# A change to a kernel

A Trainium2 kernel in Tile. Each change is traced through the code before it is run; then its result is given, and at the end why.

## The inputs

From the reference program:

~~~python
D_MODEL = 2048
BATCH = 1
SEQ = 256
DEPTH = 1
DEC_BATCH = 8
DEC_SEQ = 4
PAST_LEN = 2048
PAGE_SIZE = 128
D_MIX = D_MODEL
CONV_CH = D_MIX // 2
HGRN_WIDTH = D_MIX - CONV_CH
CONV_WIDTH = 31
HGRN_HEAD_K = 128
HGRN_HEAD_V = 128
HGRN_HEADS = HGRN_WIDTH // HGRN_HEAD_K
HGRN_CHUNK = 64
N_GROUPS = 4
EXPERTS_PER_GROUP = 8
N_EXPERTS = N_GROUPS * EXPERTS_PER_GROUP
TOP_K_IN_GROUP = 2
D_EXPERT = D_MODEL // 4
EPS = 1e-6
IN_COLS = 2 * CONV_CH + 2 * HGRN_HEADS * HGRN_HEAD_K + 2 * HGRN_HEADS * HGRN_HEAD_V
kernel_name = "hybrid_conformerconv_hgrn2_hmoe_step"
_drawn_inputs = setup_inputs
def setup_inputs(seed: int = 0) -> dict:
    key = jax.random.key(seed)
    ks = jax.random.split(key, 24)
    def nrm(k, shape, scale):
        return jax.random.normal(k, shape, jnp.float32) * scale
    return {
        'x_prompt': nrm(ks[0], (BATCH, SEQ, D_MODEL), 1.0),
        'x_sample': nrm(ks[1], (DEC_BATCH, DEC_SEQ, D_MODEL), 1.0),
        'state_conv': nrm(ks[2], (DEPTH, DEC_BATCH, CONV_WIDTH - 1, CONV_CH), 0.5),
        'state_hgrn': nrm(ks[3], (DEPTH, DEC_BATCH, HGRN_HEADS, HGRN_HEAD_K, HGRN_HEAD_V), 0.1),
        'norm_mix': 1.0 + nrm(ks[4], (DEPTH, D_MODEL), 0.02),
        'w_in': nrm(ks[5], (DEPTH, D_MODEL, IN_COLS), D_MODEL ** -0.5),
        'w_dw': nrm(ks[6], (DEPTH, CONV_WIDTH, CONV_CH), CONV_WIDTH ** -0.5),
        'b_dw': nrm(ks[7], (DEPTH, CONV_CH), 0.02),
        'ln_conv_g': 1.0 + nrm(ks[8], (DEPTH, CONV_CH), 0.02),
        'ln_conv_b': nrm(ks[9], (DEPTH, CONV_CH), 0.02),
        'lb_logits': nrm(ks[10], (DEPTH + 1, HGRN_HEADS * HGRN_HEAD_K), 0.5),
        'hgrn_norm_g': 1.0 + nrm(ks[11], (DEPTH, HGRN_HEAD_V), 0.02),
        'w_out': nrm(ks[12], (DEPTH, D_MIX, D_MODEL), D_MIX ** -0.5),
        'norm_ffn': 1.0 + nrm(ks[13], (DEPTH, D_MODEL), 0.02),
        'w_router_group': nrm(ks[14], (DEPTH, D_MODEL, N_GROUPS), D_MODEL ** -0.5),
        'b_router_group': nrm(ks[15], (DEPTH, N_GROUPS), 0.01),
        'w_router_expert': nrm(ks[16], (DEPTH, D_MODEL, N_EXPERTS), D_MODEL ** -0.5),
        'b_router_expert': nrm(ks[17], (DEPTH, N_EXPERTS), 0.01),
        'w_exp_gate': nrm(ks[18], (DEPTH, N_EXPERTS, D_MODEL, D_EXPERT), D_MODEL ** -0.5),
        'w_exp_up': nrm(ks[19], (DEPTH, N_EXPERTS, D_MODEL, D_EXPERT), D_MODEL ** -0.5),
        'w_exp_down': nrm(ks[20], (DEPTH, N_EXPERTS, D_EXPERT, D_MODEL), D_EXPERT ** -0.5),
        'norm_final': 1.0 + nrm(ks[21], (D_MODEL,), 0.02),
    }
def setup_inputs(seed=0):
    import zlib
    import numpy as np
    out = dict(_drawn_inputs(seed))
    spreads = {}
    factors = {'hgrn_norm_g': 13.645,
     'b_router_group': 200.0,
     'b_router_expert': 15.128,
     'norm_final': 20.909,
     'b_dw': 3.614,
     'ln_conv_g': 11.065,
     'ln_conv_b': 5.492,
     'norm_ffn': 4.046}
    for name, (base, spread) in spreads.items():
        noise = np.random.default_rng([zlib.crc32(name.encode()), seed]).standard_normal(out[name].shape)
        drawn = base * np.exp(spread * noise) if base else spread * noise
        out[name] = __import__('jax').numpy.asarray(drawn.astype(out[name].dtype))
    for name, factor in factors.items():
        out[name] = (out[name] * factor).astype(out[name].dtype)
    return out
~~~

## The kernel

This version passes the check below. Parts that the changes do not touch are left out, as marked.

~~~python
from contextlib import ExitStack, nullcontext
import numpy as np
import concourse.bass as bass
import concourse.tile as tile
from concourse import mybir
from concourse._compat import with_exitstack
F32 = mybir.dt.float32
F32R = mybir.dt.float32r
BF16 = mybir.dt.bfloat16
I32 = mybir.dt.int32
AF = mybir.ActivationFunctionType
ALU = mybir.AluOpType
AX = mybir.AxisListType
PSUM = bass.MemoryType.PSUM
D = 2048
KT = 16
NP = 256
NS = 32
N = NP + NS
TT = 96
NT = 3
CW = 31
NE = 32
FE = 512
CAP = 64
EXB = 2048
XPAIRS = 4
PS0 = dict(tp=5, gsm=1)
PS1 = dict(att=3, tp=2, gsm=1)
TDB = 2
PS2 = dict(y=2, tp=2, o=1, gsm=1)
PS3 = dict(att=2, tp=2, o=2)
NSPLIT = 2
XA, XB = 3, 4
PRE = 3
LASTPRE = 7
NSTT = 3
GB = 6
CUTS = 2
CUT0 = 2
VB = 2
KEEP = "scalar"
SIDE = 6
S0B = 2
LOPRI = 3000
FIRST = (24, 16)
KORD = list(range(8, 16)) + list(range(8))
EPS = 1e-6
LNEXP = "natural_log_exp_and_others"
def constants():
    p = np.arange(128)
    bq = np.zeros((8, 8, 4))
    for b in range(8):
        bq[b, b] = 1.0
    f = {
        "diag32": np.tile(np.eye(32), (4, 1)),
        "bq": np.broadcast_to(bq.reshape(1, 256), (128, 256)),
        "bv": ((p[:, None] // 4) % 8 == np.arange(8)[None, :]).astype(float),
        "s4": (p[:, None] % 32 == 0).astype(float),
        "hm": (p[:, None] // 32 == np.arange(4)[None, :]).astype(float),
    }
    g = {
        "ones": np.ones((128, NE)),
        "iota": np.broadcast_to(np.arange(128.0), (128, 128)),
        "pcol": p[:, None].astype(float),
        "tri": (p[:, None] < np.arange(TT)[None, :]).astype(float),
        "sel": (p[:, None] % 64 == np.arange(36)[None, :]).astype(float),
        "e64": np.where(p[:, None] == 0, np.arange(NE) * float(CAP), 0.0),
        "full": np.broadcast_to((np.arange(NE) + 1) * float(CAP), (128, NE)),
        "xbase": np.broadcast_to(EXB - CAP - np.arange(NE) * float(CAP), (128, NE)),
        "thr": np.broadcast_to(np.arange(1.0, 5.0) * CAP, (128, 4)),
        "bv2": f["bv"],
        "hm2": f["hm"],
        "tri8": np.broadcast_to((np.arange(8)[None, :] < np.arange(8)[:, None]).reshape(1, 64), (128, 64)),
    }
    off = {}
    for i, d in enumerate((f, g)):
        o = 0
        for k, v in d.items():
            off[k] = (i, o, o + v.shape[1])
            o += v.shape[1]
    s, t = p[:, None], p[None, :]
    m = [(s // (2 * h) == t // (2 * h)) & ((s // h) % 2 == 0) & ((t // h) % 2 == 1) for h in (1, 2, 4, 8, 16)]
    small = [np.tile(m[i][:32, :32], (4, 1)) for i in range(2)]
    m = [np.tile(x[:, (p // h) % 2 == 1], (1, 2)) for x, h in zip(m, (1, 2, 4, 8, 16))] + small
    c = {
        "id": np.eye(128, dtype=np.float32),
        "cf": np.concatenate([np.asarray(v, np.float32) for v in f.values()], axis=1),
        "cr": np.concatenate([np.asarray(v, np.float32) for v in g.values()], axis=1),
        "ci": np.concatenate(m, axis=1).astype(np.int32),
    }
    return c, off
CONSTS, COFF = constants()
@with_exitstack
def trunk_step(ctx: ExitStack, tc: tile.TileContext, a, o):
    nc = tc.nc
    V, S, G, T = nc.vector, nc.scalar, nc.gpsimd, nc.tensor
    const = ctx.enter_context(tc.tile_pool(name="const", bufs=1))
    S.preload_act_table_set(LNEXP)
    ident = const.tile([128, 128], F32, name="ident")
    S.dma_start(out=ident, in_=a["id"])
    def C(name):
        i, lo, hi = COFF[name]
        return (cr if i else cf)[:, lo:hi]
    def M(i):
        return ci[:, i * 128:(i + 1) * 128]
    eps = const.tile([128, 1], F32, name="eps")
    V.memset(eps, EPS)
    NPAR = 16 + 8 + 8 + 8 + 16 + 16 + 1
    par = const.tile([128, NPAR], F32, name="par")
    wr = const.tile([128, KT * 36 + 28], F32, name="wr")
    rbias = const.tile([TT, 36], F32, name="rbias")
    lbc = const.tile([128, 8], F32, name="lbc")
    oml = const.tile([128, 8], F32, name="oml")
    nom = const.tile([128, 8], F32, name="nom")
    psz = ctx.enter_context(tc.tile_pool(name="psz", bufs=1, space=PSUM))
    ps_stack = [ExitStack()]
    ps_now = {}
    def banks(**tags):
        ps_stack[0].close()
        ps_stack[0] = ExitStack()
        ps_now.clear()
        ps_now.update(tags, pool=ps_stack[0].enter_context(tc.tile_pool(name="psb", bufs=1, space=PSUM)))
    def bank(tag):
        if tag == "z":
            return psz.tile([128, 512], F32, name=tag, tag=tag, bufs=2)
        return ps_now["pool"].tile([128, 512], F32, name=tag, tag=tag, bufs=ps_now[tag])
    banks(**PS0)
    NSLOT = {"raw": 3, "hi": 2, "lo": 2}
    slots = ctx.enter_context(tc.tile_pool(name="slots", bufs=1))
    def wslot(tag, dt=F32):
        if tag[0] == "x":
            return xsl.tile([128, 2048], F32, name=tag, tag=tag, bufs=XA if tag == "xa" else XB)
        return slots.tile([128, 2048], dt, name=tag, tag=tag, bufs=NSLOT[tag])
    def lnexp():
        return tc.issue_after(S.preload_act_table_set(LNEXP).ins)
    def rsqrt(dst, src, scale, t, n):
        m, y = t[:, 0], t[:, 1]
        V.tensor_scalar(m, src, scale, EPS, op0=ALU.mult, op1=ALU.add)
        S.activation(y, src, AF.Ln, scale=scale, bias=eps[:n])
        S.activation(y, y, AF.Exp, scale=-0.5)
        y2 = t[:, 2]
        V.tensor_mul(y2, y, y)
        V.scalar_tensor_tensor(m, y2, -0.5, m, op0=ALU.mult, op1=ALU.mult)
        V.scalar_tensor_tensor(dst, m, 1.5, y, op0=ALU.add, op1=ALU.mult)
    early, loads = [], []
    def load_cols(src, c):
        w = wslot("raw").rearrange("p (k c) -> p k c", c=128)
        loads.append(nc.sync.dma_start(out=w, in_=src[:, :, c * 128:(c + 1) * 128]).ins)
        return w
    def project(src, c, xh, xl, xf=None, tag="z"):
        w = early.pop(0) if early else load_cols(src, c)
        if xf is not None:
            ps = bank("z")
            for k in range(KT):
                T.matmul(ps[:, :N], w[:, k], xf[k], start=k == 0, stop=k == KT - 1)
            return ps[:, :N]
        wh = wslot("hi", F32R).rearrange("p (k c) -> p k c", c=128)
        wl = wslot("lo", F32R).rearrange("p (k c) -> p k c", c=128)
        with tc.high_priority(LOPRI):
            for h in range(NSPLIT):
                ks = slice(h * KT // NSPLIT, (h + 1) * KT // NSPLIT)
                S.copy(wh[:, ks], w[:, ks])
                V.tensor_sub(wl[:, ks], w[:, ks], wh[:, ks].bitcast(F32))
        ps = bank(tag)
        for i, k in enumerate(KORD):
            T.matmul(ps[:, :N], wh[:, k], xh[k], start=i == 0, stop=False)
            T.matmul(ps[:, :N], wh[:, k], xl[k], start=False, stop=False)
            T.matmul(ps[:, :N], wl[:, k], xh[k], start=False, stop=i == KT - 1)
            if i % SIDE == SIDE - 1:
                advance()
        return ps[:, :N]
    lanes = {"H": [], "m": [], "a": []}
    def advance():
        for lane in lanes.values():
            if lane and lane[0][2]():
                try:
                    next(lane[0][1])
                except StopIteration:
                    lane.pop(0)
    def finish(upto=None):
        while any(upto in (None, name) for lane in lanes.values() for name, _, _ in lane):
            advance()
    cl = ctx.enter_context(tc.tile_pool(name="cl", bufs=1))
    def half(pool, name, tag, dt=F32):
        return pool.tile([128, 8, N], dt, name=name, tag=tag)
    def cols(*hs):
        return [h[:, k] for h in hs for k in range(8)]
    xT = cols(half(cl, "xa", "t0"), half(cl, "xb", "t1"))
    hhi = cols(half(cl, "hha", "t2", F32R), half(cl, "hhb", "t3", F32R))
    s1 = ExitStack()
    c1 = s1.enter_context(tc.tile_pool(name="c1", bufs=1))
    cf = c1.tile(list(CONSTS["cf"].shape), F32, name="cf")
    ci = c1.tile(list(CONSTS["ci"].shape), I32, name="ci")
    wdw = c1.tile([128, 8, CW], F32, name="wdw")
    on1024 = c1.tile([128, 32], F32, name="on1024")
    V.memset(on1024, 1.0 / 1024)
    on128 = c1.tile([128, 128], F32, name="on128")
    V.memset(on128, 1.0 / 128)
    hp = s1.enter_context(tc.tile_pool(name="hp", bufs=1))
    hlo = cols(half(hp, "hla", "l0", F32R), half(hp, "hlb", "l1", F32R))
    hT = cols(half(hp, "ha", "c0"), half(hp, "hb", "c1"))
    xs = ExitStack()
    xp = xs.enter_context(tc.tile_pool(name="xp", bufs=1))
    xt = xp.tile([TT, NT, D], F32, name="xt")
    x0, x1 = a["x_prompt"][0], a["x_sample"].rearrange("b t d -> (b t) d")
    def load_x(h):
        cs = slice(h * 1024, (h + 1) * 1024)
        for t in range(2):
            nc.sync.dma_start(out=xt[:, t, cs], in_=x0[t * TT:(t + 1) * TT, cs])
        nc.sync.dma_start(out=xt[0:64, 2, cs], in_=x0[192:256, cs])
        nc.sync.dma_start(out=xt[64:96, 2, cs], in_=x1[:, cs])
    load_x(0)
    prow = xp.tile([NPAR, 128], F32, name="prow")
    r = 0
    for nm, n in (("norm_mix", 16), ("b_dw", 8), ("ln_conv_g", 8), ("ln_conv_b", 8),
                  ("lb_logits", 16), ("norm_ffn", 16), ("hgrn_norm_g", 1)):
        nc.sync.dma_start(out=prow[r:r + n], in_=a[nm].rearrange("l (j p) -> (l j) p", p=128))
        r += n
    load_x(1)
    wdr = xp.tile([CW, 1024], F32, name="wdr")
    w_in = a["w_in"][0].rearrange("(k p) c -> p k c", p=128)
    early += [load_cols(w_in, c) for c in FIRST]
    nc.sync.dma_start(out=wdr, in_=a["w_dw"][0])
    nc.sync.dma_start(out=cf, in_=a["cf"])
    nc.sync.dma_start(out=ci, in_=a["ci"])
    pb = bank("gsm")
    T.transpose(pb[:, :NPAR], prow, ident[:NPAR, :NPAR])
    S.copy(par, pb[:, :NPAR])
    nmix, bdw, lng, lnb, lbl, nffn, hng = (par[:, 0:16], par[:, 16:24], par[:, 24:32], par[:, 32:40],
                                           par[:, 40:56], par[:, 56:72], par[:, 72:73])
    ssq = xp.tile([TT, NT, 2], F32, name="ssq")
    rstd = xp.tile([TT, NT], F32, name="rstd")
    rt = xp.tile([TT, 3, NT], F32, name="rt")
    junk = xp.tile([TT, 1024], F32, name="junk")
    junk2 = xp.tile([TT, 1024], F32, name="junk2")
    def xpose(k, copy):
        pb = bank("tp")
        for t in range(NT):
            T.transpose(pb[:, t * TT:(t + 1) * TT], xt[:, t, k * 128:(k + 1) * 128], ident[:TT, :TT])
        copy(xT[k], pb[:, :N])
# ... lines 242 to 256 left out
    rb = xp.tile([128, N], F32, name="rb")
# ... lines 258 to 269 left out
    lt = xp.tile([128, 4, 8], F32, name="lt")
# ... lines 271 to 282 left out
    wk = wk_stack.enter_context(tc.tile_pool(name="wk", bufs=1))
    def W(shape, name, bufs=2, dt=F32):
        return wk.tile(shape, dt, name=name, tag=name, bufs=bufs)
    xlg = const.tile([128, N], F32, name="xlg")
    def logits(ps, x, c):
        u = 64 * (c % 2)
        T.matmul(ps[u:u + 64, :N], wr[:, c * 36:c * 36 + 64], x, start=c < 2, stop=c >= KT - 2)
    def x_logits(_):
        ps = bank("tp")
        for c in range(KT):
            logits(ps, xT[c], c)
        S.copy(xlg, ps[:, :N])
# ... lines 295 to 305 left out
    def zcol(c):
        nz[0] += 1
        return project(w_in, c, hhi, hlo, hT if nz[0] <= 2 else None)
# ... lines 309 to 339 left out
    def conv_taps(j):
# ... lines 341 to 345 left out
        for w0 in range(0, CW - NSTT, 4):
            pd = cl.tile([128, 2, 4, NP], F32, name="pd", tag=f"t{npd[0] // 2 % 2}") if npd[0] % 2 == 0 else npd[1]
# ... lines 348 to 372 left out
    def split(src, j, hi, lo):
        S.copy(hi[:, j], src[:, j])
        V.tensor_sub(lo[:, j], src[:, j], hi[:, j].bitcast(F32))
    def mean(x):
        ps = bank("tp")
        for j in range(8):
            g = 32 * (j % 4)
            T.matmul(ps[g:g + 32, :N], on1024[:, :32], x(j), start=j < 4, stop=j >= 4)
        m4 = W([128, N], "rs", 1)
        S.copy(m4, ps[:, :N])
        ps = bank("tp")
        T.matmul(ps[:, :N], C("s4").to_broadcast([128, 128]), m4, start=True, stop=True)
        return ps
    def norm_mean(_):
        craw = catc[0]
        pm = mean(lambda j: craw[:, j])
        for j in range(8):
            V.tensor_sub(craw[:, j], craw[:, j], pm[:, :N])
            sqs.append(W([128, N], "sqc", 4))
            ins = S.activation(sqs[j], craw[:, j], AF.Square)
        sqs.append(ins)
    def norm_var(_):
        sqi = sqs.pop()
        pv = mean(lambda j: sqs[j])
        rs = W([128, N], "rs", 1)
        with tc.issue_after(sqi.ins), lnexp():
            S.activation(rs, pv[:, :N], AF.Ln, bias=eps)
            S.activation(rs, rs, AF.Exp, scale=-0.5)
        sqs.append(rs)
    def norm_out(j):
        x = catc[0][:, j]
        V.tensor_mul(x, x, sqs[-1])
        S.activation(x, x, AF.Silu, scale=lng[:, j:j + 1], bias=lnb[:, j:j + 1])
    sqs = []
    grp = {}
    def gate(j):
        finish(f"a{j - GB}")
        ps = zcol(40 + j)
        sg = W([128, N], "sg")
        gt = W([128, N], "gate", GB)
        with tc.high_priority():
            S.activation(sg, ps, AF.Sigmoid)
            V.scalar_tensor_tensor(gt, ps, hng, sg, op0=ALU.mult, op1=ALU.mult)
        grp["gt", j] = gt
# ... lines 417 to 431 left out
    def rms(gi):
        ms = grp.pop(("ms", gi))
        rs = W([128, 9], "rs9")
        with tc.high_priority() if gi else nullcontext(), tc.issue_after(grp.pop(("msi", gi)).ins), lnexp():
            S.activation(rs, ms[:, 480:489], AF.Ln, bias=eps)
            S.activation(rs, rs, AF.Exp, scale=-0.5)
        grp["rs", gi] = rs
# ... lines 439 to 467 left out
    def urgent(steps):
        while True:
            with tc.high_priority():
                try:
                    next(steps)
                except StopIteration:
                    return
            yield
    def attend(j):
        k, q, qf, v, fg, td = parts.pop(j)
        hh = j % 4
        if hh == 0:
            grp["q"] = W([128, 4, 32], "gsq", 1)
            grp["d"] = const.tile([128, 4, 8], F32, name="gsd", tag="gsd")
# ... lines 482 to 485 left out
        def odd(x, h):
            return x.rearrange("p (n u h) -> p n u h", u=2, h=h)[:, :, 1]
        def pair(pa, k, qf, h, o):
            for c in range(2):
                i = T.matmul(pa[:, o + c * 64:o + c * 64 + 64], k[:, c * 128:(c + 1) * 128],
                             odd(qf[:, c * 128:(c + 1) * 128], h), start=True, stop=True)
            return i.ins
        keep = G.tensor_copy if KEEP == "gpsimd" else S.copy
        def grow(k, qf, h):
            m = N if h < 4 else NP
            n = m // (2 * h)
            k2, q2 = W([128, N], "kv", VB), W([128, N], "qv", VB)
            (ki, qi), (ko, qo) = [[x[:, :m].rearrange("p (n u h) -> p n u h", u=2, h=h) for x in y]
                                  for y in ((k, qf), (k2, q2))]
            tv = td[h][:, :2 * n].rearrange("p (n u) -> p n u", u=2)
            V.tensor_mul(ko[:, :, 0], ki[:, :, 0], tv[:, :, 1:2].to_broadcast([128, n, h]))
            keep(ko[:, :, 1], ki[:, :, 1])
            V.tensor_mul(qo[:, :, 1], qi[:, :, 1], tv[:, :, 0:1].to_broadcast([128, n, h]))
            keep(qo[:, :, 0], qi[:, :, 0])
            return k2, q2
        def blend(m, pa, o):
            h = 1 << m
            V.copy_predicated(odd(att[:, 0:2].rearrange("p c t -> p (c t)"), h),
                              M(m).rearrange("p (n h) -> p n h", h=h),
                              pa[:, o:o + 128].rearrange("p (n h) -> p n h", h=h))
# ... lines 511 to 570 left out
        T.matmul(po[:, 0:128], tok[:, 0], att[:, 0], start=True, stop=True)
        T.matmul(po[:, 128:256], tok[:, 1], att[:, 1], start=True, stop=False)
        T.matmul(po[:, 128:256], tok[:, 0], att[:, 2], start=False, stop=True)
        T.matmul(po[:, 256:384], tok[:, 2], tok[:, 0], start=True, stop=False)
        i = T.matmul(po[:, 256:384], tok[:, 3], tok[:, 1], start=False, stop=True).ins
        st = W([128, 128], "st", 1)
        if j == 0:
# ... lines 578 to 588 left out
    def sample(gi):
        gps, qes, dec = grp["ps"], grp["q"], grp["d"]
        tok = const.tile([128, 2, 128], F32, name="toks", tag="toks")
# ... lines 592 to 614 left out
    def load_state(h):
        s0[h] = W([128, 8, 128], "s0", S0B)
        nc.sync.dma_start(out=s0[h], in_=a["state_hgrn"][0, :, h].rearrange("b d v -> d b v"))
# ... lines 618 to 642 left out
    def pair_step(p):
        if p == 2:
            for h in (4, 5, 6):
                load_state(h)
        pair_state(p)
        if p == 2:
            load_state(7)
    def sample_out(gi, tok, att4):
# ... lines 651 to 653 left out
        po = bank("att")
        T.matmul(po[:, 0:128], ost, ident, start=True, stop=False)
        T.matmul(po[:, 0:128], tok[:, 1], att4.rearrange("p h t -> p (h t)"), start=False, stop=True)
        S.copy(cath[0][:, gi * 4:gi * 4 + 4, NP:], po[:, 0:128].rearrange("p (h t) -> p h t", t=32))
        sq = W([128, 128], "sqs", 1)
# ... lines 659 to 662 left out
    late = []
    def later(f, urge=False):
        def run(j):
            with tc.high_priority() if urge else nullcontext():
                f(j)
            return
            yield
        return run
    beside = {"H": lambda j: urgent(attend(j)), "p": later(pair_step, True), "s": later(sample), "R": later(rms),
              "m": later(norm_mean), "v": later(norm_var), "f": later(norm_out), "a": later(gated)}
    at_once = {"c": conv_z, "t": conv_taps, "h": head, "g": gate, "x": x_logits}
    for step in ("h0 H0 c0 h1 H1 x t0 c1 h2 H2 t1 c2 h3 H3 t2 c3 s0 R0 h4 H4 t3 c4 h5 H5 p2 t4 c5 c6 h6 H6 t5 c7 t6 h7 H7 t7 p3 s1 R1 g0 a0 g1 a1 m v g2 a2 g3 a3 f0 f1 f2 f3 f4 f5 f6 f7 g4 g5 a4 a5 g6 g7 a6 a7").split():
        kind, j = step[0], int(step[1:] or 0)
        if kind in beside:
            lane = "a" if kind == "a" else "m" if kind in "mvf" else "H"
            ready = (lambda j=j: ("rs", j // 4) in grp) if kind == "a" else lambda: True
            lanes[lane].append((step, beside[kind](j), ready))
        else:
# ... lines 681 to 688 left out
    sm = ctx.enter_context(tc.tile_pool(name="sm", bufs=1))
    acc = sm.tile([TT, NT, D], F32, name="acc")
    xsl = ctx.enter_context(tc.tile_pool(name="xs", bufs=1))
    p2 = ExitStack()
    w2 = p2.enter_context(tc.tile_pool(name="w2", bufs=1))
# ... lines 694 to 698 left out
    cr = sm.tile(list(CONSTS["cr"].shape), F32, name="cr")
    nc.sync.dma_start(out=cr, in_=a["cr"])
    onb = sm.tile([TT, TT], BF16, name="onb")
    V.memset(onb, 1.0)
    trib = sm.tile([TT, TT], BF16, name="trib")
    V.tensor_copy(trib, C("tri")[:TT])
    e64 = sm.tile([TT, NE], BF16, name="e64")
    V.tensor_copy(e64, C("e64")[:TT])
    ssq2 = sm.tile([TT, NT, KT], F32, name="ssq2")
    w_out = a["w_out"][0].rearrange("(k p) c -> p k c", p=128)
    prl = bank("gsm")
    ring = ["xa"] * XA + ["xb"] * (XB - 3) + ["raw", "raw", "raw", "hi", "lo", "hi", "lo"] + ["xb"] * 3
    xring = ["raw"] * 3 + ["hi"] * 2
    nslot = [0]
    def xslot(over=False):
        r = xring if over else ring
        tag = r[nslot[0] % len(r)]
        nslot[0] += 1
        return wslot(tag)
    wgv = a["w_exp_gate"][0].rearrange("e (q p k) f -> e q p k f", p=128, k=4)
# ... lines 719 to 721 left out
    npm = sm.tile([128, KT], F32, name="npm")
    nc.sync.dma_start(out=npm.rearrange("p (q i) -> p q i", i=4),
                      in_=a["norm_ffn"].rearrange("l (q p i) -> p (l q) i", p=128, i=4))
    def wlast(e0, e1, q, cuts):
        ws = [xslot().rearrange("p (k c) -> p k c", c=512) for _ in range(2)]
        for i in range(cuts):
            ks = slice(i * 4 // cuts, (i + 1) * 4 // cuts)
            for w, e in zip(ws, (e0, e1)):
                nc.sync.dma_start(out=w[:, ks], in_=wlv[e, q, :, ks])
        return ws
    def wload(which, e, q):
        if isinstance(e, int) and (which, e, q) in ahead:
            return ahead.pop((which, e, q))
        view = (wgv, wuv, wdv[:, q // 2])[which]
        i = q % 2 if which == 2 else q
        w = xslot(not isinstance(e, int)).rearrange("p (k c) -> p k c", c=1024 if which == 2 else 512)
        src = view[e, i] if isinstance(e, int) else view[bass.ds(e, 1), i].rearrange("e p k c -> (e p) k c")
        nc.sync.dma_start(out=w, in_=src)
        return w
# ... lines 741 to 745 left out
    def late_loads():
        for hh in range(4):
            nc.sync.dma_start(out=ls0[hh // 2][:, hh % 2],
                              in_=a["state_hgrn"][0, :, 4 + hh].rearrange("b d v -> d b v"))
            G.tensor_mul(ls0[hh // 2][:, hh % 2], ls0[hh // 2][:, hh % 2],
                         ldec[:, hh, :, None].to_broadcast([128, 8, 128]))
        G.tensor_mul(lvx, ltok[:, None, 1].to_broadcast([128, 8, 128]),
                     C("bv2")[:, :, None].to_broadcast([128, 8, 128]))
        G.tensor_mul(lkm, ltok[:, None, 0].to_broadcast([128, 4, 128]),
                     C("hm2")[:, :, None].to_broadcast([128, 4, 128]))
    def late_state():
        for hh in range(4):
            st = ls0[hh // 2][:, hh % 2]
            for u in range(2):
                su = st[:, 4 * u:4 * u + 4]
                pn = bank("z")
                T.matmul(pn, lkm[:, hh], lvx[:, 4 * u:4 * u + 4], start=True, stop=False)
                T.matmul(pn, ident, su, start=False, stop=True)
                S.copy(su, pn.rearrange("p (b v) -> p b v", v=128))
            G.dma_start(out=o["new_hgrn_sample"][0, :, 4 + hh].rearrange("b d v -> d b v"), in_=st)
    ahead = {}
    def load_ahead(i, e=0):
        which, q, u = i // 8, i % 8 // 2, i % 2
        ahead[which, e + u, q] = wload(which, e + u, q)
    for c in range(KT):
        with tc.high_priority() if c < 2 else nullcontext():
            ps = project(w_out, c, chi, clo, tag="zzyy"[c % 4])
        xc = w2.tile([128, N], F32, name="xc", tag="xc", bufs=3)
# ... lines 774 to 780 left out
        jk = w2.tile([TT, 128], F32, name="jk", tag="jk", bufs=2)
# ... lines 782 to 786 left out
        if c == 2:
            with tc.issue_after(loads[-1]):
                late_loads()
        if PRE <= c < PRE + XA + XB - 3:
            with tc.issue_after(loads[-1]):
                load_ahead(c - PRE)
    def sv(shape, name, dt=F32):
        return sm.tile(shape, dt, name=name)
    def tv(shape, name, dt=F32):
        return w2.tile(shape, dt, name=name)
    def b3(x, n):
        return x[:, :, None].to_broadcast([TT, NT, n])
# ... lines 799 to 811 left out
    h2 = [cl.tile([TT, D], F32, name=f"h2{t}", tag=f"t{t}") for t in range(NT)]
    def by_four(x, inner):
        return x.rearrange("a (q p i) -> a q i p" if inner else "a (q i p) -> a q i p", p=128, i=4)
# ... lines 815 to 844 left out
    def b4(x):
        return x.to_broadcast([TT, NT, 4, 8])
# ... lines 847 to 858 left out
    for t in range(NT):
        T.matmul(pr[:TT, t * NE:(t + 1) * NE], onb, e64, start=True, stop=False)
        for u in range(t):
            T.matmul(pr[:TT, t * NE:(t + 1) * NE], onb, mb[:, u], start=False, stop=False)
        T.matmul(pr[:TT, t * NE:(t + 1) * NE], trib, mb[:, t], start=False, stop=True)
    exn = tv([TT, NE, 4], "exn")
    V.tensor_tensor(exn, pn[:TT, :NE, None].to_broadcast([TT, NE, 4]),
# ... lines 866 to 873 left out
    kk = tv([TT, 2, NT, NE], "kk")
    key = sv([TT, 2, NT], "key")
    ov = tv([TT, NT, NE], "ov")
    V.tensor_tensor(ov, place, C("full")[:TT, None, :].to_broadcast([TT, NT, NE]), op=ALU.is_ge)
    for i in range(2):
        V.tensor_mul(kk[:, i], oh[:, i], place)
    V.reduce_sum(key, kk, axis=AX.X)
    V.tensor_mul(oh, oh, ov[:, None].to_broadcast([TT, 2, NT, NE]))
    V.tensor_mul(oh.rearrange("p i t e -> p (i t) e"), oh.rearrange("p i t e -> p (i t) e"),
                 ex[:, None, 1].to_broadcast([TT, 2 * NT, NE]))
    kx = tv([TT, 2, NT], "kx")
    V.reduce_sum(kx, oh, axis=AX.X)
    V.tensor_add(key, key, kx)
    rows = sv([128, 4, N], "rows")
    xei = sv([1, 9], "xei", I32)
    def weights():
# ... lines 890 to 906 left out
        V.tensor_mul(wts[:, 1], wts[:, 0], dd)
        for i, src in enumerate((key[:, 0], key[:, 1], wts[:, 0], wts[:, 1])):
            pb = bank("z")
            for t in range(NT):
                T.transpose(pb[:, t * TT:(t + 1) * TT], src[:, t:t + 1].to_broadcast([TT, 128]), ident[:TT, :TT])
            nc.any.tensor_copy(rows[:, i], pb[:, :N])
    def overflow_ids():
        xid = sv([1, 8, NE], "xid")
        V.tensor_tensor(xid, xs1[0:1, None, 1:].to_broadcast([1, 8, NE]),
                        C("iota")[0:1, 0:8, None].to_broadcast([1, 8, NE]), op=ALU.is_le)
        xe = sv([1, 9], "xe")
        V.reduce_sum(xe[:, 0:8], xid, axis=AX.X)
        V.tensor_scalar(xe[:, 0:8], xe[:, 0:8], float(NE - 1), None, op0=ALU.min)
        V.tensor_copy(xe[:, 8:9], xs1[0:1, NE:NE + 1])
        V.tensor_copy(xei, xe)
    p2.close()
    banks(**PS3)
    ek = ctx.enter_context(tc.tile_pool(name="ek", bufs=1))
    def X(shape, name, bufs=2, dt=F32):
        return ek.tile(shape, dt, name=name, tag=name, bufs=bufs)
    last_mm = [None]
    def in_turn(f, *args, **kw):
        with tc.issue_after(last_mm[0]) if last_mm[0] is not None else nullcontext():
            i = f(*args, **kw)
        last_mm[0] = i.ins
        return i
    def mm(*args, **kw):
        return in_turn(T.matmul, *args, **kw)
    class Pair:
        def __init__(self, e0, e1, base, last=False):
            self.e, self.base, self.last = (e0, e1), base, last
            self.pg, self.y = [], {}
        def onehot(self):
            kd = key
            self.P = P = X([TT, NT, 128], "P")
            if self.base:
                kd = X([TT, 2, NT], "kd")
                V.tensor_scalar(kd, key, -float(self.base), None, op0=ALU.add)
            for t in range(NT):
                V.tensor_scalar(P[:, t], iot, kd[:, 0, t:t + 1], None, op0=ALU.is_equal)
                pi = V.scalar_tensor_tensor(P[:, t], iot, kd[:, 1, t:t + 1], P[:, t], op0=ALU.is_equal, op1=ALU.add)
            return pi
        def gather(self, q):
            if q == 0:
                self.xg = cl.tile([128, KT, 128], F32, name="xg", tag="t3")
            pb = bank("tp").rearrange("p (a b) -> p a b", b=128)
            for i in range(4):
                k = 4 * q + i
                for t in range(NT):
                    mm(pb[:, i], h2[t][:, k * 128:(k + 1) * 128], self.P[:, t], start=t == 0, stop=t == NT - 1)
            V.tensor_mul(self.xg[:, 4 * q:4 * q + 4], pb, npm[:, 4 * q:4 * q + 4, None].to_broadcast([128, 4, 128]))
        def gu(self, vi, q):
            if q == 0:
                self.pg.append(bank("att"))
            ws = [wload(vi, e, q) for e in self.e]
            for i in range(4):
                k = 4 * q + i
                for u, w in enumerate(ws):
                    mi = mm(self.pg[vi][64 * u:64 * u + 64], self.xg[:, k, 64 * u:64 * u + 64], w[:, i],
                            start=k == 0, stop=k == KT - 1)
            return mi
        def slots(self):
            sc = X([128, 1], "sc")
            V.tensor_scalar(sc, C("pcol"), float(self.base), None, op0=ALU.add)
            pj = X([128, N], "pj", 1)
            self.wc = wc = X([128, 3], "wc")
            for i in range(2):
                V.scalar_tensor_tensor(pj, rows[:, i], sc, rows[:, 2 + i], op0=ALU.is_equal, op1=ALU.mult,
                                       accum_out=wc[:, i:i + 1])
            V.tensor_add(wc[:, 2:3], wc[:, 0:1], wc[:, 1:2])
            V.tensor_scalar(pj, rows[:, 0], sc, None, op0=ALU.is_equal)
            self.PT = X([128, N], "PT", 1, F32R)
            V.scalar_tensor_tensor(self.PT, rows[:, 1], sc, pj, op0=ALU.is_equal, op1=ALU.add)
        def hidden(self):
            self.hid = X([128, FE], "hid", 1)
            si = S.activation(self.hid, self.pg[0], AF.Silu)
            V.tensor_mul(self.hid, self.hid, self.pg[1])
            return si
        def turn(self):
            pb = bank("tp").rearrange("p (a b) -> p a b", b=128)
            for f in range(4):
                in_turn(T.transpose, pb[:, f], self.hid[:, f * 128:(f + 1) * 128], ident)
            self.hd = X([128, 4, 128], "hd", 1)
            S.copy(self.hd, pb)
        def down(self, h, g):
            if g == 0:
                self.py = [bank("o") for _ in range(2)]
            ws = [wload(2, e, 2 * h + g) for e in self.e]
            for k in range(2):
                f = 2 * g + k
                for c in range(2):
                    for u, w in enumerate(ws):
                        mm(self.py[c][64 * u:64 * u + 64], self.hd[:, f, 64 * u:64 * u + 64],
                           w[:, k, c * 512:(c + 1) * 512], start=f == 0, stop=f == 3)
        def out(self, c, py):
            yh, yl = X([128, 512], "yh", 2, F32R), X([128, 512], "yl", 2, F32R)
            S.activation(yh, py, AF.Copy, scale=self.wc[:, 2:3])
            V.scalar_tensor_tensor(yl, py, self.wc[:, 2:3], yh.bitcast(F32), op0=ALU.mult, op1=ALU.subtract)
            self.y[c] = (yh, yl)
        def combine(self, c, tags):
            ps = [bank(tags[t]) for t in range(NT)]
            for t in range(NT):
                for i, y in enumerate(self.y[c]):
                    mm(ps[t][:TT], self.PT[:, t * TT:(t + 1) * TT], y, start=i == 0, stop=i == 1)
            for t in range(NT):
                av = acc[:, t, c * 512:(c + 1) * 512]
                V.tensor_add(av, av, ps[t][:TT])
    CT = ("z", "z", "tp")
    def pair_down(p, between=lambda: None):
        for g in range(2):
            p.down(0, g)
        for c in range(2):
            p.out(c, p.py[c])
        between()
        p.down(1, 0)
        p.combine(0, CT)
        p.down(1, 1)
        py = p.py
        p.combine(1, CT)
        return py
    def pair_alone(p):
        p.onehot()
        p.gather(0)
        for vi in range(2):
            for q in range(4):
                p.gu(vi, q)
                if vi == 0 and q < 3:
                    p.gather(q + 1)
        p.slots()
        p.hidden()
        p.turn()
        py = pair_down(p)
        for c in (2, 3):
            p.out(c, py[c - 2])
            p.combine(c, CT)
    def regular_pairs():
        ps = [Pair(2 * i, 2 * i + 1, 128 * i) for i in range(NE // 2 - 1)]
        before, py = None, None
        for n, p in enumerate(ps):
            after = ps[n + 1] if n + 1 < len(ps) else None
            if n == 0:
                pi = p.onehot()
                p.gather(0)
            for vi in range(2):
                for q in range(4):
                    mi = p.gu(vi, q)
                    if n == 0 and vi == 0:
                        if q == 0:
                            late_state()
                        if q < 3:
                            p.gather(q + 1)
                        if q == 0:
                            with tc.issue_after(pi.ins), tc.issue_after(mi.ins):
                                weights()
                                overflow_ids()
                    if before is not None and vi == 0 and q < 2:
                        before.out(2 + q, py[q])
                        before.combine(2 + q, CT)
                if vi == 0:
                    if after is not None:
                        after.onehot()
                    p.slots()
            p.hidden()
            if after is not None:
                after.gather(0)
                after.gather(1)
            p.turn()
            if after is not None:
                after.gather(2)
            py = pair_down(p, (lambda: after.gather(3)) if after is not None else lambda: None)
            before = p
        for c in (2, 3):
            before.out(c, py[c - 2])
            before.combine(c, CT)
    def last_pair(p):
        p.onehot()
        p.gather(0)
        for vi in range(2):
            for q in range(4):
                p.gu(vi, q)
                if vi == 0 and q < 3:
                    p.gather(q + 1)
        final_weights()
        p.slots()
        si = p.hidden()
        with tc.issue_after(si.ins):
            fin["pre"] = lnexp()
        p.turn()
        for c in range(4):
            w0, w1 = wlast(*p.e, c, CUTS if c >= CUT0 else 1)
            py = bank("o")
            for f in range(4):
                for u, w in enumerate((w0, w1)):
                    T.matmul(py[64 * u:64 * u + 64], p.hd[:, f, 64 * u:64 * u + 64], w[:, f], start=f == 0, stop=f == 3)
            p.out(c, py)
            yh, yl = p.y[c]
            for t in range(NT):
                pz = bank("att" if (3 * c + t) % 2 else "z")
                for i, y in enumerate((yh, yl)):
                    T.matmul(pz[:TT], p.PT[:, t * TT:(t + 1) * TT], y, start=i == 0, stop=i == 1)
                av = acc[:, t, c * 512:(c + 1) * 512]
                V.tensor_add(av, av, pz[:TT])
            final_chunk(c)
    fin = {}
    def final_weights():
        row = cl.tile([1, D], F32, name="nfr", tag="t0")
        G.dma_start(out=row, in_=a["norm_final"][None, :])
        one = X([1, TT], "one", 1)
        V.memset(one, 1.0)
        fin["nf"] = cl.tile([TT, D], F32, name="nf", tag="t1")
        for c in range(4):
            pz = bank("z")
            T.matmul(pz[:TT], one, row[:, c * 512:(c + 1) * 512], start=True, stop=True)
            S.copy(fin["nf"][:, c * 512:(c + 1) * 512], pz[:TT])
        fin["jk"] = cl.tile([TT, 4, 512], F32, name="jk", tag="t2")
        fin["fs"] = X([TT, NT, 4], "fs", 1)
    def final_chunk(c):
        cs = slice(c * 512, (c + 1) * 512)
        nf, jk, fs = fin["nf"], fin["jk"], fin["fs"]
        for t in range(NT):
            av = acc[:, t, cs]
            if c == 3 and t == 2:
                V.scalar_tensor_tensor(jk[:, 3], av, 1.0, av, op0=ALU.mult, op1=ALU.mult, accum_out=fs[:, t, c:c + 1])
            else:
                S.activation(jk[:, t], av, AF.Square, accum_out=fs[:, t, c:c + 1])
            if c < 2:
                V.tensor_mul(av, av, nf[:, cs])
        if c < 3:
            return
        rf = X([TT, NT], "rf", 1)
        V.reduce_sum(rf, fs, axis=AX.X)
        with fin["pre"]:
            rsqrt(rf, rf, 1.0 / D, X([TT, 3, NT], "rft", 1), TT)
        yo, ys = o["y_prompt"][0], o["y_sample"].rearrange("b t d -> (b t) d")
        for t in range(NT):
            r = rf[:, t:t + 1]
            n = 512 if t == 0 else 1024
            for i in range(0, 1024, n):
                lo, hi = slice(i, i + n), slice(1024 + i, 1024 + i + n)
                S.activation(acc[:, t, lo], acc[:, t, lo], AF.Copy, scale=r)
                V.scalar_tensor_tensor(acc[:, t, hi], acc[:, t, hi], r, nf[:, hi], op0=ALU.mult, op1=ALU.mult)
                if t == 0:
                    nc.sync.dma_start(out=yo[:TT, lo], in_=acc[:, t, lo])
                    nc.sync.dma_start(out=yo[:TT, hi], in_=acc[:, t, hi])
            if t == 1:
                nc.sync.dma_start(out=yo[TT:2 * TT], in_=acc[:, t])
            elif t == 2:
                nc.sync.dma_start(out=yo[192:256], in_=acc[0:64, t])
                nc.sync.dma_start(out=ys, in_=acc[64:96, t])
    regular_pairs()
    for i in range(LASTPRE):
        load_ahead(i, NE - 2)
    regular = nslot[0]
    nx = nc.values_load(xei[0:1, 8:9], min_val=0, max_val=8,
                        skip_runtime_bounds_check_because="a sum of at most eight overflow tiles")
    def overflow(i):
        with tc.If(nx > 2 * i):
            ids = [nc.values_load(xei[0:1, 2 * i + u:2 * i + u + 1], engines=[mybir.EngineType.SP],
                                  min_val=0, max_val=NE - 1,
                                  skip_runtime_bounds_check_because="clamped to the last expert on the chip")
                   for u in range(2)]
            nslot[0] = 0
            last_mm[0] = None
            pair_alone(Pair(ids[0], ids[1], EXB + 128 * i))
            if i + 1 < XPAIRS:
                overflow(i + 1)
    overflow(0)
    nslot[0] = regular
    last_mm[0] = None
    last_pair(Pair(NE - 2, NE - 1, 128 * (NE // 2 - 1), last=True))
    ps_stack[0].close()
_INS = ['x_prompt', 'x_sample', 'state_conv', 'state_hgrn', 'norm_mix', 'w_in', 'w_dw', 'b_dw', 'ln_conv_g',
        'ln_conv_b', 'lb_logits', 'hgrn_norm_g', 'w_out', 'norm_ffn', 'w_router_group', 'b_router_group',
        'w_router_expert', 'b_router_expert', 'w_exp_gate', 'w_exp_up', 'w_exp_down', 'norm_final']
_OUTS = [('y_prompt', (1, 256, 2048)), ('y_sample', (8, 4, 2048)), ('new_conv_prompt', (1, 1, 30, 1024)),
         ('new_hgrn_prompt', (1, 1, 8, 128, 128)), ('new_conv_sample', (1, 8, 30, 1024)),
         ('new_hgrn_sample', (1, 8, 8, 128, 128))]
def build(inputs):
    import concourse.bacc as _bacc
    nc = _bacc.Bacc("TRN2", target_bir_lowering=False, num_devices=1)
    arrays, a, o = {}, {}, {}
    for name in _INS + ["id", "cf", "cr", "ci"]:
        arr = np.ascontiguousarray(CONSTS[name] if name in CONSTS else inputs[name])
        arrays[f"in_{name}_dram"] = arr
        a[name] = nc.dram_tensor(f"in_{name}_dram", arr.shape, mybir.dt.from_np(arr.dtype),
                                 kind="ExternalInput").ap()
    for i, (name, shape) in enumerate(_OUTS):
        o[name] = nc.dram_tensor(f"out_{i}_dram", shape, F32, kind="ExternalOutput").ap()
    with tile.TileContext(nc, schedule_with_timeline_sim=True) as tc:
        trunk_step(tc, a, o)
    return nc, arrays
def kernel(**inputs):
    from concourse.bass_utils import run_bass_kernel_spmd as _run
    nc, arrays = build(inputs)
    r = _run(nc, [arrays], core_ids=[0])
    return tuple(r.results[0][f"out_{i}_dram"] for i in range(len(_OUTS)))
~~~

## The check

Each version is built for the chip and then run in the instruction-level simulator with its race detector on. The run must end, and the outputs must be finite and agree with the reference within bounds. A version can fail by a data race, a semaphore race, a deadlock, NaN or inf, wrong values, a read of memory that it has not written, or a refusal by the build. The simulator fills memory that was never written with NaN and refuses most reads of bytes that still belong to an earlier tile. Tile gives a tile its slot at its first write; tiles of one tag take their slots in the order in which the code first writes them, while other ready work may be reordered; a deadlock over slots is found when the kernel is built. The race detector takes semaphore waits and drains, with what follows from them, as order. Queue order serves between TensorE's matmuls and transposes, except in the row-tile case below; on another engine it does not order a compute instruction's write after an earlier compute instruction's read, whatever the distance. It also counts as data races, when nothing orders them, two engines on one PSUM bank and 32-partition quadrant, reads included; two matmuls from different row tiles of one tiling mode into one bank and quadrant; and two Pool instructions in which different Q7 cores both read or both write the same 16 partitions, the cores being counted from each operand's start partition. A wait on an engine's compute instruction covers its earlier compute instructions. Most reads of SBUF or PSUM bytes last written under another tensor's name are refused, padding included.

## Change 1, to the kernel above

~~~diff
--- before.py
+++ after.py
@@ -31,7 +31,7 @@
 PS2 = dict(y=2, tp=2, o=1, gsm=1)
 PS3 = dict(att=2, tp=2, o=2)
 NSPLIT = 2
-XA, XB = 3, 4
+XA, XB = 4, 5
 PRE = 3
 LASTPRE = 7
 NSTT = 3
@@ -1183,7 +1183,7 @@
          ('new_hgrn_sample', (1, 8, 8, 128, 128))]
 def build(inputs):
     import concourse.bacc as _bacc
-    nc = _bacc.Bacc("TRN2", target_bir_lowering=False, num_devices=1)
+    nc = _bacc.Bacc("TRN2", target_bir_lowering=False, num_devices=1, dynamic_dma_scratch_size=2048)
     arrays, a, o = {}, {}, {}
     for name in _INS + ["id", "cf", "cr", "ci"]:
         arr = np.ascontiguousarray(CONSTS[name] if name in CONSTS else inputs[name])
~~~

### Trace

1. Hunks in order.
   - `XA, XB = 4, 5`: tag "xa" goes from 3 to 4 slots and "xb" from 4 to 5, each `[128, 2048]` F32 (8192 bytes per partition). The constants also shape `ring` and the range `PRE <= c < PRE + XA + XB - 3`.
   - `dynamic_dma_scratch_size=2048`: the software DMA descriptor carveout, read by no line of the kernel itself.

2. Space. The slots grow by 2 x 8192 = 16384 bytes. The Trainium skill gives 224 KiB active per partition on trn2 and a 16 KiB descriptor carveout, leaving about 208 KiB. A carveout of 2048 bytes would return 14336, so the net need is 2048 bytes. Printed parts of the expert phase:
   - slots 7 x 8192 = 57344; `xsl` 9 x 8192 = 73728
   - `t0`..`t3` 4 x 9216 = 36864; `acc` 24576
   - `rows` 4608; `cr` 469 x 4 = 1876
   - `ek` about 18 KiB and const about 6 KiB

   That is near 218 KiB against 222. The homes of `ls0`, `lvx`, `lkm` and some other tiles are left out, so the total cannot be formed. Space stays open as a lesser risk.

3. The carveout itself. Pool-issued DMAs in print are the four state stores in `late_state` and the one `norm_final` row. The state store has runs of 128 floats over 128 x 8 rows. The Trainium skill lists descriptor overflow of the carveout as a hang cause, but gives no way to size this smaller one. It remains a small risk.

4. The ring. Before: 3 xa, 1 xb, 3 raw, hi lo hi lo, 3 xb, which is 14 entries. After: indices 0-3 xa, 4-5 xb, 6-8 raw, 9 hi, 10 lo, 11 hi, 12 lo, 13-15 xb, which is 16 entries. Per-tag counts match the slots: xa 4, xb 5, raw 3, hi 2, lo 2.

5. Early load-ahead. The range is now c = 3..8, so six calls with i = 0..5: `which` 0, q 0..2, u 0 and 1. They take indices 0-5, only xa and xb, which the projection does not use. Does `project(w_out, ...)`, still taking raw/hi/lo, meet them? No: `wslot` sends "x" tags to `xsl`. The first `gu` calls pop those six from `ahead` in order, and further loads continue at nslot 6. This place is sound.

6. Count of slots after the regular pairs. Each pair takes 2 x 4 x 2 = 16 gate/up tiles and 2 x 2 x 2 = 8 down tiles, so 24. Fifteen pairs (`NE // 2 - 1`) take 360, the six early ones included.

7. `for i in range(LASTPRE): load_ahead(i, NE - 2)` takes positions 360..366.
   - Before: 360 mod 14 = 10, giving lo, xb, xb, xb, xa, xa, xa. None is raw or hi.
   - After: 360 mod 16 = 8, giving indices 8..14: raw, hi, lo, hi, lo, xb, xb. One raw slot and both hi slots now hold weights of experts 30 and 31.

8. Who releases them? The tiles sit in `ahead` and are popped by `wload` only in `last_pair`'s `p.gu(0, q)`, after `overflow(0)` in the code. The entries are (0, q, expert): raw is q 0 of expert 30, hi is q 0 of expert 31, and the second hi is q 1 of expert 31.

9. What does the overflow path ask for? `xring = ["raw"] * 3 + ["hi"] * 2`, with `nslot[0] = 0` on entry. `pair_alone` calls `gu(0, 0)`: raw, raw. `gu(0, 1)`: raw, hi. The expert ids are not ints, so `wload` bypasses `ahead` and calls `xslot(True)`. The hi tile needs one of two hi slots, both held by preloads first written earlier under the same tag. Their readers are the last pair's matmuls.

10. Could those matmuls be moved ahead of the If? An If body is scheduled as one unit without interleaving. `last_pair`'s `self.pg.append(bank("att"))` also comes after the overflow's `att` tiles, and tiles of one tag are first written in code order. So the last pair's gate matmuls need the overflow's `att` tiles placed first, and the overflow body needs a hi slot that only those matmuls free: a cycle. The If is traced at build whatever `nx` is at run time, so a run without overflow does not escape it.

11. Other places: the `wlast` and `down` loads of the last pair continue from 367 round the same ring, and their slots free in program order; nothing further is found.

12. Ranking. The slot cycle is certain on the printed lines and is met while the kernel is built. A refusal for space cannot be excluded, since some tiles are unseen, but the carveout was cut to pay for nearly all of the growth. The forecast is a deadlock over the "hi" slots, found at build.

Verdict before the run: it deadlocks (chance of passing: 4 in 100).

### Result

The version deadlocked.

~~~text
DeadlockException: Deadlock detected!
Tile nfr_12251 (needed by I-12252, InstDMACopy from kernel.py::1113) is waiting for a slot of tag 't0' of pool 'cl' (bufs=1); all of that tag's slots are held by h20_6204.
Tile lo_12326 (needed by I-12328, InstDMACopy from kernel.py::730) is waiting for a slot of tag 'lo' (without tag= or offset=, a tile's tag is its name) of pool 'slots' (bufs=2); all of that tag's slots are held by lo_10856, lo_10860.
Tile xb_12362 (needed by I-12364, InstDMACopy from kernel.py::730) is waiting for a slot of tag 'xb' (without tag= or offset=, a tile's tag is its name) of pool 'xs' (bufs=5); all of that tag's slots are held by xb_10862, xb_10864, xb_12192, xb_12227, xb_12229.
Tile raw_10905 (needed by I-10873, BassTileConditionalBlock from kernel.py::1163) is waiting for a slot of tag 'raw' (without tag= or offset=, a tile's tag is its name) of pool 'slots' (bufs=3); only 1 of that tag's slots is held (by raw_10852), but this control-flow block can't start until as many are free as its body uses.
If the tiles on a line above must be live at the same time, raise bufs= for their tag or give some of them another tag.
  line 1200, in kernel: nc, arrays = build(inputs)
  line 1195, in build: with tile.TileContext(nc, schedule_with_timeline_sim=True) as tc:
~~~

## Trying a fix

Steps 7 to 10 found this. `raw_10852` is the `raw` preload at ring index 8, and `lo_10856`, `lo_10860` are indices 10 and 12. The block `I-10873` needs every `raw` slot free. The preloads must start at index 13, where seven x entries follow.

~~~diff
--- before.py
+++ after.py
@@ -1155,4 +1155,5 @@
                 nc.sync.dma_start(out=ys, in_=acc[64:96, t])
     regular_pairs()
+    nslot[0] = len(ring) - 3
     for i in range(LASTPRE):
         load_ahead(i, NE - 2)
~~~

The seven preloads now take indices 13, 14, 15, 0, 1, 2, 3: three `xb` and four `xa`, within 5 and 4 slots. No `raw` or `hi` tile crosses the conditional block. The last pair resumes at index 4 and all its waits point backwards. Skipping five entries changes no tag's capacity. Space for left-out tiles and the 2048-byte descriptor scratch, which the deadlock may have hidden, remain the main risks. Chance of passing: 77 in 100.

The patched version passed the check.

The pass confirms that starting the preloads at index 13 removes the slot cycle, and that the enlarged slots and smaller scratch pass the check; the patched version was not run on a chip. The patch cures the fault, adds no explicit dependency and keeps the change whole; the loads only wait for other slots of the ring. The cause says the preloads "must start at index 13, where seven x entries follow"; nine x entries follow, and any start from 12 to 15 spares `raw` and `hi`.

## Why change 1 failed

A conditional block is scheduled as one unit and, for a tag of which its body's own tiles hold no slot yet, starts only when as many slots of that tag are free as its body uses; the message states this rule. A tile written before the block and still to be read after it therefore may not hold a slot that the body needs.

Before the change the ring had 14 entries: 360 mod 14 = 10 gave lo, xb, xb, xb, xa, xa, xa, which spared raw and hi. With 16 entries the first preload holds one of three raw slots until `last_pair` reads it, while the body uses all three.

On a chip. The build stops while the instructions are being ordered, so no program exists and nothing reaches a chip.

The trace in hindsight. The forecast of a deadlock at build was right. Steps 7 and 10 decided it, and both hold.

Step 12 is incomplete in "a deadlock over the "hi" slots": the message names raw for the block. Step 9 had the clue, since the body's third tile is raw and precedes its first hi, and step 7 had already put a preload on raw. Both hi slots are held by preloads as well, by the ring arithmetic, though the message does not list them.

Two smaller statements are false and do not touch the verdict. Step 11 speaks of `down` loads of the last pair, but `last_pair` never calls `down`: past the preloads it loads through `gu` and `wlast`. Step 8 gives the keys of `ahead` as (0, q, expert), while the code writes `ahead[which, e + u, q]`; the experts and quarters it names are right.

The doubts of steps 2 and 3, space and the smaller descriptor carveout, are settled for the build and simulator: the patched version keeps `XA, XB = 4, 5` and `dynamic_dma_scratch_size=2048`. Step 2's total rested partly on left-out lines, as it said.

To carry over. When a change alters the length of a slot ring shared by preloads and a conditional block, recompute where the preloads land and check that no slot the block's body needs is held by a tile that is still to be read after the block.
